# A change to a kernel

A Trainium2 kernel in raw Bass. Each change is traced through the code before it is run; then its result is given, and at the end why.

## The inputs

From the reference program:

~~~python
D_MODEL = 1024
BATCH = 1
SEQ = 256
DEPTH = 1
N_MEM = 256
EPS = 1e-5
NEG = -1e30
BIG = 1e30
N_HEADS_A = 8
N_KV_A = 2
HG_A = N_HEADS_A // N_KV_A
DH_A = 64
CMP_BLOCK = 32
CMP_STRIDE = 16
SUB_PER_CMP = CMP_BLOCK // CMP_STRIDE
SLC_BLOCK = 64
SUB_PER_SLC = SLC_BLOCK // CMP_STRIDE
N_SEL = 16
WINDOW = 512
PHI_HIDDEN = 128
Q_BLOCK = 64
N_HEADS_B = 4
DH_B = 128
CONV_K = 4
CHUNK = 64
NSA_Q = N_HEADS_A * DH_A
NSA_KV = N_KV_A * DH_A
NSA_GATES = 3 * N_HEADS_A
M_INNER = N_HEADS_B * DH_B
IN_COLS = NSA_Q + 6 * NSA_KV + NSA_GATES + 2 * M_INNER + 2 * N_HEADS_B + 2 * D_MODEL
N_HEADS_X = 4
DH_X = D_MODEL // N_HEADS_X
N_EXPERTS = 32
TOP_K = 4
D_FF = D_MODEL
SWIGLU_LIMIT = 7.0
SWIGLU_ALPHA = 1.702
MOE_BLOCK = 256
kernel_name = 'hybrid_nsa_mlstm_moe_block'
~~~

The reference program's inputs, by name, type and shape:

~~~text
x: float32 [1, 256, 1024]
mem: float32 [1, 256, 1024]
g_mix: float32 [1, 1024]
w_in: float32 [1, 1024, 4384]
pe_cmp_k: float32 [1, 32, 64]
pe_cmp_v: float32 [1, 32, 64]
w_phi1_k: float32 [1, 2048, 128]
w_phi2_k: float32 [1, 128, 64]
w_phi1_v: float32 [1, 2048, 128]
w_phi2_v: float32 [1, 128, 64]
w_conv: float32 [1, 4, 512]
b_conv: float32 [1, 512]
w_q_m: float32 [1, 4, 128, 128]
w_k_m: float32 [1, 4, 128, 128]
w_v_m: float32 [1, 4, 128, 128]
b_i: float32 [1, 4]
b_f: float32 [1, 4]
mh_gain: float32 [1, 512]
skip_m: float32 [1, 512]
w_up_a: float32 [1, 512, 1024]
w_up_b: float32 [1, 512, 1024]
w_o_mix: float32 [1, 1024, 1024]
g_x: float32 [1, 1024]
g_mem: float32 [1, 1024]
w_q_x: float32 [1, 1024, 1024]
w_k_x: float32 [1, 1024, 1024]
w_v_x: float32 [1, 1024, 1024]
w_o_x: float32 [1, 1024, 1024]
g_ffn: float32 [1, 1024]
w_router: float32 [1, 1024, 32]
b_router: float32 [1, 32]
w_gu: float32 [1, 32, 1024, 2048]
b_gu: float32 [1, 32, 2048]
w_down: float32 [1, 32, 1024, 1024]
b_down: float32 [1, 32, 1024]
g_final: float32 [1024]
~~~

## The kernel

This version passes the check below. Parts that the changes do not touch are left out, as marked.

~~~python
from contextlib import ExitStack
import concourse.bass as bass
from concourse import mybir
F32 = mybir.dt.float32
I32 = mybir.dt.int32
ALU = mybir.AluOpType
ACT = mybir.ActivationFunctionType
AX = mybir.AxisListType
P = 128
T = 256
TT = T // P
D = 1024
C = D // P
EPS = 1e-5
NEG = -1e30
HA, DA = 8, 64
PAIRS = HA // 2
# ... lines 18 to 20 left out
HM, DM = 4, 128
HX = 4
NE, TOPK = 32, 4
SLOTS = 64
# ... lines 25 to 33 left out
GB0 = GA0 + D
GW = XM0 - KW0
GCOL = GW + 2 * HM
R_MIX, R_X, R_MEM, R_FFN, R_BC, R_WC, R_GAIN, R_SKIP, R_PEK, R_PEV = 0, 8, 16, 24, 32, 36, 52, 56, 64, 96
SLOT_N = 6
SLOT_W = 4096
PIECES = ["q", "kcvs", "kwg", "xm", "phi", "op", "ga0", "ga1", "gb0", "gb1",
# ... lines 41 to 48 stand in the diff
FILL = [("ga", n) for n in range(4)] + [("gb", n) for n in range(4)] + \
# ... lines 50 to 55 stand in the diff
    for h in range(HA + 1):
        if h >= 1:
            g += [f"ta{h - 1}", f"tb{h - 1}"]
        if h < HA:
            g += [f"sc{h}_0", f"sc{h}_1"] + filler_names(h)[:1]
        if h == 1:
            g += ["mv0", "mv1", "mq0", "mq1", "mq2", "mq3"]
# ... lines 63 to 65 left out
            g += [f"mb{h - 2}", f"ms{h - 2}"]
        if h == HA:
            g += ["ty0", "ty1"]
        if h >= 2 and h % 2 == 0:
            g += [f"pv{h // 2 - 1}"]
        if h < HA:
# ... lines 72 to 83 stand in the diff
def placed_groups():
    at, uses = {}, [0] * BANKS
    for name, b in [(name, i % BANKS) for i, name in enumerate(group_order())] + ROUTING:
        at[name] = (b, uses[b])
        uses[b] += 1
    return at
AT = placed_groups()
YB = 0
GBK, UBK, XBK, ZBK = 4, 5, 6, 7
def program(nc, A, out):
    ctx = ExitStack()
    with ctx:
        def sb(name, shape, dt=F32):
            return ctx.enter_context(nc.sbuf_tensor(name, shape, dt))
        def sem(name):
            return ctx.enter_context(nc.semaphore(name))
# ... lines 100 to 106 left out
        r_tp, r_hT = r_odd[1][:, 0:2 * HM * T], r_odd[1][:, 2 * HM * T:SLOT_W]
# ... lines 108 to 110 left out
        r_ga = sb("r_ga", [P, C * T])
# ... lines 112 to 116 left out
        r_tmp = r_tp[:, 0:HM * T]
        r_p = r_tp[:, HM * T:2 * HM * T]
# ... lines 119 to 130 left out
        w2 = early(2 * DA).rearrange("p (k d) -> p k d", k=2)
# ... lines 132 to 167 left out
        x_tok = r_x[:].rearrange("p (t d) -> p t d", t=TT)
# ... lines 169 to 175 left out
        oxT = memT
        kx = r_kx[:].rearrange("p (c t) -> p c t", c=C)
        wm = r_kx[:, 0:3 * HM * DM].rearrange("p (k h e) -> p k h e", k=3, h=HM)
        sga = r_ga[:].rearrange("p (c t) -> p c t", c=C)
# ... lines 180 to 190 left out
        xm = r_xm.rearrange("p (h t) -> p h t", h=HM)
        ybT = xm
        xc = r_xc.rearrange("p (h t) -> p h t", h=HM)
        conv = r_tmp.rearrange("p (h t) -> p h t", h=HM)
        hs = r_tmp.rearrange("p (t h e) -> p t h e", t=TT, h=HM)
        blocks = r_dm[:, 0:2 * CMP_BLOCK * NCMP].rearrange("p (k g s j) -> p k g s j", k=2, g=2, s=CMP_STRIDE)
# ... lines 197 to 202 stand in the diff
        hid_rows, hidT, hid2 = r_p[:, 0:P], r_p[:, P:2 * P], r_p[:, 2 * P:3 * P]
        gelT = r_p[:, 3 * P:4 * P].rearrange("p (g k j) -> p g k j", g=2, k=2)
        pxT = r_dm[:].rearrange("p (b m t) -> p b m t", b=2, m=2)
        junk = {"mix": r_hT, "mem": r_memT, "x": r_xs, "ffn": r_xs}
        lg = r_gb[:, 0:64].rearrange("p (t e) -> p t e", t=TT)
        lgm = r_gb[:, 64:128].rearrange("p (t e) -> p t e", t=TT)
# ... lines 209 to 249 left out
        loaded = [sem(f"loaded{i}") for i in range(SLOT_N)]
        freed = [sem(f"freed{i}") for i in range(SLOT_N)]
        filled = [sem(f"filled{i}") for i in range(BANKS)]
        drained = [sem(f"drained{i}") for i in range(BANKS)]
        vrow_clear, vec_loaded, gmix_loaded = sem("vrow_clear"), sem("vec_loaded"), sem("gmix_loaded")
        x_loaded, mem_loaded = [sem(f"x_loaded{t}") for t in range(TT)], sem("mem_loaded")
        first_sq, first_root = sem("first_sq"), sem("first_root")
        small_loaded, wm_loaded, x_again, wr_loaded = sem("small_loaded"), sem("wm_loaded"), sem("x_again"), sem("wr_loaded")
        late_loaded, gfin_loaded = sem("late_loaded"), sem("gfin_loaded")
        odd_loaded = [sem(f"odd_loaded{j}") for j in range(HEADS)]
        odd_freed = [sem(f"odd_freed{j}") for j in range(HEADS)]
        consts, p_chain = sem("consts"), sem("p_chain")
        v_chain, a_chain = sem("v_chain"), sem("a_chain")
        sq_done, msq_ready = sem("sq_done"), sem("msq_ready")
        std_ready, xs_ready = sem("std_ready"), sem("xs_ready")
        gate_e, blk_ready, gelu_in = sem("gate_e"), sem("blk_ready"), sem("gelu_in")
        gelu_e, gelu_done = sem("gelu_e"), sem("gelu_done")
        fabs_ready, softp_ready = sem("fabs_ready"), sem("softp_ready")
        rows_ready, em_done = sem("rows_ready"), sem("em_done")
        conv_ready, silu_e, xc_ready = sem("conv_ready"), sem("silu_e"), sem("xc_ready")
        cm_in, cm_e, cm_done = sem("cm_in"), sem("cm_e"), sem("cm_done")
# ... lines 271 to 276 stand in the diff
        r_ovf, r_sel = sem("r_ovf"), sem("r_sel")
        place_ready, placeg_ready = sem("place_ready"), sem("placeg_ready")
        gathered, xg_ready = sem("gathered"), sem("xg_ready")
        g_limited, sig_done, h_ready = sem("g_limited"), sem("sig_done"), sem("h_ready")
        cur_ready, ht_done, hT_ready, g_chain = sem("cur_ready"), sem("ht_done"), sem("hT_ready"), sem("g_chain")
        pt_done, scat_ready = sem("pt_done"), sem("scat_ready")
        half_biased = sem("half_biased")
        yslot_ready, scattered = sem("yslot_ready"), [sem(f"scattered{t}") for t in range(TT)]
        rest_loaded = [sem(f"rest_loaded{j}") for j in range(3)]
        eps_ready, fin_std, fin_rstd = sem("eps_ready"), sem("fin_std"), sem("fin_rstd")
        out_ready, out_sem = sem("out_ready"), sem("out_sem")
        slot_of, need = {}, {}
        dmas = [0] * SLOT_N
        for n, name in enumerate(PIECES):
            s = n % SLOT_N
            dmas[s] += DMAS.get(name, 1)
            slot_of[name], need[name] = s, 16 * dmas[s]
        eslot = {name: (len(PIECES) + j) % SLOT_N for j, name in enumerate(EXPERT_PIECES)}
        def bank(name):
            return ps[:, AT[name][0], :]
        def drained_of(eng, name):
            b, turn = AT[name]
            eng.wait_ge(drained[b], turn + 1)
        def filled_of(eng, name):
            b, turn = AT[name]
            eng.wait_ge(filled[b], turn + 1)
        def is_block(i, n):
            return isinstance(i, int) and i == n
        def wslot(name, rows_, width):
            return ring[:, slot_of[name], 0:rows_ * width].rearrange("p (c n) -> p c n", c=rows_)
        phi_rows = ring[:, slot_of["phi"]].rearrange("p (k s n) -> p k s n", k=2, s=CMP_STRIDE)
# ... lines 308 to 315 left out
        def _(sp):
            x_dram = A["x"][0].rearrange("(t p) d -> p t d", p=P)
            for t in range(TT):
                sp.dma_start(x_tok[:, t], x_dram[:, t]).then_inc(x_loaded[t], 16)
            def piece(name):
                s = slot_of[name]
# ... lines 322 to 324 left out
                w8 = wslot(name, C, 512)
# ... lines 326 to 329 left out
                elif name == "kwg":
                    w = wslot(name, C, GCOL)
# ... lines 332 to 334 left out
                elif name == "phi":
                    pairs = []
                    for kind in range(2):
                        src = A["w_phi1_" + "kv"[kind]][0].rearrange("(s d) n -> d s n", d=DA)
                        for half in range(2):
                            pairs.append((phi_rows[half * DA:(half + 1) * DA, kind],
                                          src[:, half * CMP_STRIDE:(half + 1) * CMP_STRIDE]))
# ... lines 342 to 346 left out
                elif name == "ua":
                    pairs = [(wslot(name, PAIRS, D), A["w_up_a"][0].rearrange("(c p) n -> p c n", p=P))]
                elif name == "ub":
                    pairs = [(wslot(name, HM, D), A["w_up_b"][0].rearrange("(c p) n -> p c n", p=P))]
                else:
                    src = {"kx": "w_k_x", "vx": "w_v_x", "om": "w_o_mix", "qx": "w_q_x", "ox": "w_o_x"}[name[:2]]
                    a = 512 * int(name[2])
                    pairs = [(w8, cols(A[src], a, a + 512))]
                for dst, src in pairs:
                    sp.dma_start(dst, src).then_inc(loaded[s], 16)
# ... lines 357 to 361 left out
            for name, r, n in (("g_x", R_X, C), ("g_mem", R_MEM, C), ("g_ffn", R_FFN, C),
# ... lines 363 to 374 left out
            sp.dma_start(w2[:, 0], A["w_phi2_k"][0]).then_inc(small_loaded, 16)
            sp.dma_start(w2[:, 1], A["w_phi2_v"][0]).then_inc(small_loaded, 16)
# ... lines 377 to 381 left out
            def expert_piece(e, j):
                name = EXPERT_PIECES[j]
                s = eslot[name]
                if j < 4:
                    dst, src = ring[:, s].rearrange("p (k n) -> p k n", k=2), gu_dram[e, j]
                else:
                    dst, src = ring[:, s].rearrange("p (k n) -> p k n", k=4), dn_dram[e, j - 4]
                sp.dma_start(dst, src).then_inc(loaded[s], 16)
            def first_block(part):
                for j in part:
                    filled_of(sp, LAST_USE[PIECES[len(PIECES) + j - SLOT_N]])
                    expert_piece(0, j)
# ... lines 394 to 409 left out
            first_block(range(2))
            filled_of(sp, "pv3")
            odd_piece(1, 3)
            odd_half(1, 0, 0)
            filled_of(sp, "ub3")
            odd_half(1, 2, 0)
            first_block(range(2, 4))
            filled_of(sp, "sx3")
# ... lines 418 to 425 stand in the diff
            odd_half(1, 1, 1)
            even_heads(1)
            others(1)
            for p in (1, 2):
                odd_heads(p)
                others(p * 2)
# ... lines 432 to 438 left out
            def in_halves(dst, src, n, whole, rest):
                sp.dma_start(dst[:, 0:n // 2], src[:, 0:n // 2]).then_inc(whole, 16)
                sp.dma_start(dst[:, n // 2:n], src[:, n // 2:n]).then_inc(rest, 16)
# ... lines 442 to 450 left out
            in_halves(ring[:, s].rearrange("p (k n) -> p k n", k=4), dn_dram[NE - 1, 1], 4, loaded[s], rest_loaded[2])
# ... lines 452 to 462 left out
            for t in range(TT):
                for n in range(2):
                    part = slice(n * 512, (n + 1) * 512)
                    sp.wait_ge(out_ready, 2 * t + n + 1)
                    sp.dma_start(out[0, t * P:(t + 1) * P, part], x_tok[:, t, part]).then_inc(out_sem, 16)
            sp.wait_ge(out_sem, 16 * 2 * TT)
        @block.gpsimd
        def _(pool):
            count = [0]
            def link(ins):
                count[0] += 1
                ins.then_inc(p_chain, 1)
                pool.wait_ge(p_chain, count[0])
# ... lines 476 to 512 left out
        @block.scalar
        def _(act):
            count = [0]
            def link(ins):
                count[0] += 1
                ins.then_inc(a_chain, 1)
                act.wait_ge(a_chain, count[0])
# ... lines 520 to 527 stand in the diff
                nc.scalar.activation(std[:, 2 * n:2 * n + 2], msq[:, 2 * n:2 * n + 2], ACT.Sqrt).then_inc(std_ready, 1)
            def gained(name, dst, g0, n):
                filled_of(act, name)
                b, _ = AT[name]
                for j in range(2):
                    last = nc.scalar.activation(dst[:, 2 * n + j], bank(name)[:, j * T:(j + 1) * T], ACT.Copy,
                                                scale=vT[:, g0 + 2 * n + j:g0 + 2 * n + j + 1])
                last.then_inc(drained[b], 1)
            def copy(name, dst, src, func=ACT.Copy, **kw):
                filled_of(act, name)
                nc.scalar.activation(dst, src, func, **kw).then_inc(drained[AT[name][0]], 1)
# ... lines 539 to 544 left out
            nc.scalar.activation(junk["mix"][:, 0:D], x_tok[:, 0], ACT.Square, accum_out=ss[:, 0:1]).then_inc(sq_done, 1)
# ... lines 546 to 554 left out
            for half in range(2):
                for g in range(2):
                    nc.scalar.activation(kskw[half * DA:(half + 1) * DA, 1, g], bank("kwvw")[g * DA:(g + 1) * DA, 0:T],
# ... lines 558 to 563 left out
            nc.scalar.activation(gates[:].rearrange("p t h b -> p (t h b)"),
                                 gates[:].rearrange("p t h b -> p (t h b)"), ACT.Tanh, scale=0.5).then_inc(gate_e, 1)
            act.wait_ge(fabs_ready, 1)
            link(nc.scalar.activation(rows[:, 3], rows[:, 2], ACT.Exp, scale=-1.0))
            nc.scalar.activation(rows[:, 3], rows[:, 3], ACT.Ln, bias=1.0).then_inc(softp_ready, 1)
            act.wait_ge(conv_ready, 1)
            nc.scalar.activation(r_xc, r_tmp, ACT.Tanh, scale=0.5).then_inc(silu_e, 1)
            drained_of(act, "vec")
            copy("op0", so[:, 0], bank("op0"), ACT.Tanh, scale=0.5)
            act.wait_ge(gelu_in, 1)
            nc.scalar.activation(hid2, hid2, ACT.Tanh, scale=0.7978845608028654).then_inc(gelu_e, 1)
            copy("op1", so[:, 1], bank("op1"), ACT.Tanh, scale=0.5)
# ... lines 576 to 580 left out
            nc.scalar.activation(emcol, cmcol[:, 1], ACT.Exp, scale=-1.0).then_inc(em_done, 1)
            def filler(name):
                kind, n = name[:2], int(name[2])
                if kind == "ga":
                    copy(name, sga[:, 2 * n:2 * n + 2], bank(name).rearrange("p (c t) -> p c t", c=2),
                         ACT.Tanh, scale=0.5)
                elif kind == "gb":
                    copy(name, sgb[:, 2 * n:2 * n + 2], bank(name).rearrange("p (c t) -> p c t", c=2),
                         ACT.Tanh, scale=0.5)
                elif kind == "kx":
                    copy(name, kx[:, 2 * n:2 * n + 2], bank(name).rearrange("p (c t) -> p c t", c=2))
            for h in range(HA + 1):
                if h >= 1:
                    copy(f"ta{h - 1}", pT[:, (h - 1) % 2, 0], bank(f"ta{h - 1}"))
                if h < HA:
# ... lines 596 to 604 left out
                    for t in range(TT):
                        act.wait_ge(s_fac, 2 * h + t + 1)
                        for b in range(2):
                            last = nc.scalar.activation(pr[:, t, b, 0:P * (t + 1)], pr[:, t, b, 0:P * (t + 1)],
                                                        ACT.Copy, scale=fac[:, 2 * t + b:2 * t + b + 1])
                        last.then_inc(s_prob, 1)
                if h == 1:
                    for m in range(HM):
                        filled_of(act, f"mq{m}")
                        nc.scalar.activation(mqk[:, m, 0], bank(f"mq{m}")[:, 0:T], ACT.Copy)
                        nc.scalar.activation(mqk[:, m, 1], bank(f"mq{m}")[:, T:2 * T], ACT.Copy,
                                             scale=float(DM) ** -0.5).then_inc(drained[AT[f"mq{m}"][0]], 1)
                if 2 <= h <= 5:
                    m = h - 2
                    drained_of(act, f"mb{m}")
                    nc.scalar.activation(r_dm[:, (m % 2) * 512:(m % 2) * 512 + 384],
                                         r_dm[:, (m % 2) * 512:(m % 2) * 512 + 384], ACT.Exp,
                                         scale=-1.0).then_inc(dm_e, 1)
# ... lines 623 to 628 left out
                if h == HA:
                    act.dma_start(x_tok, A["x"][0].rearrange("(t p) d -> p t d", p=P)).then_inc(x_again, 16)
# ... lines 631 to 634 left out
            squares(2, "x", x_tok, "om")
# ... lines 636 to 640 left out
            copy("qx0", qx[:, 0:2], bank("qx0").rearrange("p (c t) -> p c t", c=2))
            copy("qx1", qx[:, 2:4], bank("qx1").rearrange("p (c t) -> p c t", c=2))
            def cross_exp(h):
                act.wait_ge(cx_max, h + 1)
                for t in range(TT):
                    j = 2 * (h % 2) + t
                    last = nc.scalar.activation(px[h // 2][:, j], bank(f"sx{h}")[:, t * T:(t + 1) * T], ACT.Exp,
                                                bias=nmaxx[:, 2 * h + t:2 * h + t + 1], scale=rs16[:, t:t + 1],
                                                accum_out=rsumx[:, 2 * h + t:2 * h + t + 1])
                last.then_inc(drained[AT[f"sx{h}"][0]], 1)
            def cross_scale(h):
                act.wait_ge(cx_inv, h + 1)
                for t in range(TT):
                    j = 2 * (h % 2) + t
                    last = nc.scalar.activation(px[h // 2][:, j], px[h // 2][:, j], ACT.Copy,
                                                scale=rinvx[:, 2 * h + t:2 * h + t + 1])
                last.then_inc(cx_prob, 1)
            def cross_out(h):
                copy(f"ox{h}", oxT[:, 2 * h:2 * h + 2], bank(f"ox{h}").rearrange("p (c t) -> p c t", c=2))
# ... lines 660 to 663 left out
            copy("qx3", qx[:, 6:8], bank("qx3").rearrange("p (c t) -> p c t", c=2))
# ... lines 665 to 676 left out
            squares(3, "ffn", x_tok, "ro")
# ... lines 678 to 681 left out
            def block_steps(i, last=False):
                act.wait_ge(g_limited, i + 1)
                nc.scalar.activation(sig, gact, ACT.Sigmoid, scale=1.702).then_inc(sig_done, 1)
# ... lines 685 to 701 left out
            for t in range(TT):
# ... lines 703 to 706 left out
                nc.scalar.activation(std[:, t:t + 1], ss[:, t:t + 1], ACT.Sqrt, scale=1.0 / D,
                                     bias=eps_col).then_inc(fin_std, 1)
        @block.tensor
        def _(pe):
            mm = nc.tensor.matmul
            def begin(name):
                b, turn = AT[name]
                if turn:
                    pe.wait_ge(drained[b], turn)
                return ps[:, b, :]
            def end(name, ins):
                ins.then_inc(filled[AT[name][0]], 1)
            def weights(name):
                pe.wait_ge(loaded[slot_of[name]], need[name])
            def transpose4(name, src, n):
                o = begin(name)
                for j in range(2):
                    for t in range(TT):
                        last = nc.tensor.transpose(o[:, j * T + t * P:j * T + t * P + P],
                                                   src[:, t, (2 * n + j) * P:(2 * n + j + 1) * P], ident[:])
                end(name, last)
            def feature_group(name, ws, src, kk=C, ready=None):
                o = begin(name)
                for j, w in enumerate(ws):
                    for k in range(kk):
                        if ready and j == 0:
                            ready(k)
                        last = mm(o[:, j * T:(j + 1) * T], w(k), src[:, k, :], start=(k == 0), stop=(k == kk - 1))
                return last
            def token_part(o, w, n, src, t, ready=None):
                for k in range(C):
                    if ready:
                        ready(k)
                    last = mm(o, src[:, k, t * P:(t + 1) * P], w[:, k, 0:n], start=(k == 0), stop=(k == C - 1))
                return last
            def stationary(w, j):
                return lambda k: w[:, k, j * P:(j + 1) * P]
            def chunks_of(prefix):
                return lambda k: drained_of(pe, f"{prefix}{k // 2}")
# ... lines 746 to 749 left out
            for t in range(TT):
                pe.wait_ge(x_loaded[t], 16)
                for n in range(4):
                    for j in range(2):
                        last = nc.tensor.transpose(oo[n][:, j * T + t * P:j * T + t * P + P],
                                                   x_tok[:, t, (2 * n + j) * P:(2 * n + j + 1) * P], ident[:])
# ... lines 756 to 762 left out
            weights("q")
            w = wslot("q", C, 512)
            for n in range(2):
                last = feature_group(f"q{n}", [stationary(w, 2 * n), stationary(w, 2 * n + 1)], hT, ready=chunks_of("tm"))
# ... lines 767 to 769 left out
            weights("kcvs")
            w = wslot("kcvs", C, 512)
            end("kcvc", feature_group("kcvc", [stationary(w, 0), stationary(w, 1)], hT))
            feature_group("ksvs", [stationary(w, 2)], hT)
            for t in range(TT):
                last = token_part(bank("ksvs")[:, T + t * P:T + t * P + P], w[:, :, 384:512], P, hT, t)
            end("ksvs", last)
            weights("kwg")
            w = wslot("kwg", C, GCOL)
            feature_group("kwvw", [stationary(w, 0)], hT)
            for t in range(TT):
                last = token_part(bank("kwvw")[:, T + t * P:T + t * P + P], w[:, :, P:2 * P], P, hT, t)
            end("kwvw", last)
            def narrow(name, cols_, src, ready=None):
                o = begin(name)
                for k in range(C):
                    if ready:
                        ready(k)
                    j = 32 * (k % 4)
                    last = mm(o[j:j + 32, 0:T], cols_(k), src[:, k, :], start=(k < 4), stop=(k >= 4),
                              skip_group_check=True)
                end(name, last)
            narrow("nw", lambda k: w[:, k, 2 * P:2 * P + 32], hT)
            weights("xm")
            w = wslot("xm", C, 512)
# ... lines 795 to 807 left out
            weights("phi")
# ... lines 809 to 818 left out
            weights("op")
            w = wslot("op", C, 512)
            end("op0", token_part(begin("op0"), w, 512, hT, 0))
# ... lines 822 to 824 left out
            end("op1", token_part(begin("op1"), w, 512, hT, 1))
# ... lines 826 to 828 left out
            for g in range(2):
                for half in range(2):
                    mm(o[half * DA:(half + 1) * DA, g * CW:g * CW + NCMP], w2[:, 0], gelT[:, g, 0, 0:NCMP],
                       start=True, stop=True)
            for g in range(2):
                last = mm(o[0:NCMP, 2 * CW + g * DA:2 * CW + (g + 1) * DA], gelT[:, g, 1, 0:NCMP], w2[:, 1],
# ... lines 835 to 850 left out
            for t in range(TT):
                for c in range(PAIRS):
                    for half in range(2):
                        a = (t * PAIRS + c) * CW
                        last = mm(oo[half][:, a:a + NCMP], qT[half * DA:(half + 1) * DA, c, t * P:(t + 1) * P],
                                  kcT[half * DA:(half + 1) * DA, c // 2, 0:NCMP], start=True, stop=True)
                        if t == TT - 1 and c == PAIRS - 1:
                            end(("csA", "csB")[half], last)
            def first_part(name):
                n = int(name[2])
                weights(f"vx{n // 2}")
                o, w = begin(name), wslot(f"vx{n // 2}", C, 512)
                for k in range(C // 2):
                    mm(o, memT[:, k, (n % 2) * P:(n % 2 + 1) * P], w[:, k, :], start=(k == 0), stop=False)
            def second_part(name):
                n = int(name[2])
                w = wslot(f"vx{n // 2}", C, 512)
# ... lines 868 to 871 left out
            def filler(name):
                kind, n = name[:2], int(name[2])
                half = f"{kind}{n // 2}"
                weights(half)
                w = wslot(half, C, 512)
                if kind in ("ga", "gb"):
                    src = hT
                else:
                    src = memT
                    for m in range(4):
                        drained_of(pe, f"te{m}")
                if kind == "vx":
                    last = token_part(begin(name), w, 512, memT, n % 2)
                else:
                    j = 2 * (n % 2)
                    last = feature_group(name, [stationary(w, j), stationary(w, j + 1)], src)
                end(name, last)
            for h in range(HA + 1):
# ... lines 890 to 904 left out
                if h < HA:
                    c, half, g = h // 2, h % 2, h // PAIRS
                    drained_of(pe, "ksvs")
                    drained_of(pe, "kwvw")
                    for t in range(TT):
                        o = begin(f"sc{h}_{t}")
                        n = P * (t + 1)
                        for b in range(2):
                            last = mm(o[:, b * n:(b + 1) * n], qT[half * DA:(half + 1) * DA, c, t * P:(t + 1) * P],
                                      kskw[half * DA:(half + 1) * DA, b, g, 0:n], start=True, stop=True)
                        end(f"sc{h}_{t}", last)
# ... lines 916 to 963 left out
                if h >= 2 and h % 2 == 0:
# ... lines 965 to 971 left out
                    for b in range(2):
                        for half in range(2):
                            mm(o[half * DA:(half + 1) * DA, 0:T], vsvw[:, b, 0, vg], pT[:, half, 0, b * T:(b + 1) * T],
                               start=(b == 0), stop=False)
                    for b in range(2):
                        for half in range(2):
                            mm(o[half * DA:(half + 1) * DA, P:T], vsvw[:, b, 1, vg],
                               pT[:, half, 1, b * P:(b + 1) * P], start=False, stop=False)
                    for half in range(2):
                        last = mm(o[half * DA:(half + 1) * DA, 0:T], vc[0:NCMP, g],
                                  pT[0:NCMP, half, 1, T:2 * T], start=False, stop=True)
# ... lines 983 to 988 left out
            weights("ua")
            weights("ub")
            drained_of(pe, "ty0")
            drained_of(pe, "ty1")
            for n in range(4):
                w = wslot("ub", HM, D)
                end(f"ub{n}", feature_group(f"ub{n}", [stationary(w, 2 * n), stationary(w, 2 * n + 1)], ybT, HM))
                if n == 0:
# ... lines 997 to 1025 stand in the diff
                j = 2 * (n % 2)
                end(f"qx{n}", feature_group(f"qx{n}", [stationary(w, j), stationary(w, j + 1)], hT,
                                            ready=chunks_of("tx")))
            def cross_scores(h):
                drained_of(pe, f"qx{h}")
                o = begin(f"sx{h}")
                for t in range(TT):
# ... lines 1033 to 1044 left out
            def cross_values(h):
                drained_of(pe, f"pt{h}")
                o = begin(f"ox{h}")
# ... lines 1048 to 1051 left out
                end(f"ox{h}", last)
# ... lines 1053 to 1058 left out
            cross_query(2)
            cross_scores(1)
            cross_query(3)
            cross_scores(2)
            cross_turn(0)
            cross_scores(3)
            for h in range(1, HX):
# ... lines 1066 to 1072 stand in the diff
                mm(ps[:, b, :], ident[:], x_tok[:, t, n * 512:(n + 1) * 512], start=True, stop=False,
                   skip_group_check=True)
            residual_start(0, 0)
            residual_start(0, 1)
            pe.wait_ge(wr_loaded, 16)
            narrow("rw", lambda k: wr[:, k, :], hT, chunks_of("tf"))
            residual_start(1, 0)
# ... lines 1080 to 1086 left out
            o = begin("slot")
            mm(o[:, 0:NE], strict[:, 0:P], mask[:, 0], start=True, stop=True)
            mm(o[:, NE:2 * NE], strict[:, P:T], mask[:, 0], start=True, stop=False)
            end("slot", mm(o[:, NE:2 * NE], strict[:, 0:P], mask[:, 1], start=False, stop=True))
# ... lines 1091 to 1103 left out
            def scatter():
                for t in range(TT):
                    for n in range(2):
                        half = slice(n * SLOTS, (n + 1) * SLOTS)
                        last = mm(ps[:, YB + 2 * t + n, :], scat[half, t * P:(t + 1) * P], y_slot[half, :],
                                  start=False, stop=False, skip_group_check=True)
                    last.then_inc(scattered[t], 1)
            def halves(bk, stationary_, moving, start, stop):
                for n in range(2):
                    last = mm(ps[n * SLOTS:(n + 1) * SLOTS, bk, :], stationary_, moving(n), start=start, stop=stop,
                              skip_group_check=True)
# ... lines 1115 to 1148 left out
            def down_biases():
                drained_of(pe, "cnt")
                for half in range(2):
                    if half:
                        pe.wait_ge(half_biased, 4)
                    for t in range(TT):
                        for n in range(2):
                            strip = slice((2 * n + half) * NE, (2 * n + half + 1) * NE)
                            mm(ps[:, YB + 2 * t + n, half * T:(half + 1) * T], gateT4[strip, t * P:(t + 1) * P],
                               bdn_rows[strip, :], start=False, stop=False, skip_group_check=True).then_inc(half_biased, 1)
# ... lines 1159 to 1161 left out
            def piece_rows(j, uses, odd):
# ... lines 1163 to 1166 left out
                pe.wait_ge(loaded[s], uses * 16 + (16 * dmas[s] + 16))
                w = ring[:, s].rearrange("p (k n) -> p k n", k=2 if j < 4 else 4)
                return lambda k, a: w[:, k, a:a + 512]
            def biases():
                for b in range(2):
                    for n in range(2):
                        q = 2 * b + n
                        mm(ps[n * SLOTS:(n + 1) * SLOTS, GBK + b, :], cur[q * NE:(q + 1) * NE, :],
                           bgu_rows[q * NE:(q + 1) * NE, :], start=True, stop=False, skip_group_check=True)
# ... lines 1176 to 1270 left out
            drained_of(pe, "slot")
# ... lines 1272 to 1289 left out
        def _(dve):
            count = [0]
            V = nc.vector
            def link(ins):
                count[0] += 1
                ins.then_inc(v_chain, 1)
                dve.wait_ge(v_chain, count[0])
            def drain(name, ins):
                ins.then_inc(drained[AT[name][0]], 1)
            def norm(n, src, dst):
# ... lines 1300 to 1304 left out
                for t in range(TT if dst is not None else 0):
                    V.tensor_scalar(dst[:, t], src[:, t], rstd[:, 2 * n + t:2 * n + t + 1], None, ALU.mult)\
                        .then_inc(xs_ready, 1)
            def gained(name, dst, g0, n):
                filled_of(dve, name)
                g = vT[:, g0 + 2 * n:g0 + 2 * n + 2].unsqueeze(2).broadcast_to([P, 2, T])
                drain(name, V.tensor_tensor(dst[:, 2 * n:2 * n + 2],
# ... lines 1312 to 1316 left out
            V.scalar_tensor_tensor(out=junk["mix"][:, D:2 * D], in0=x_tok[:, 1], scalar=1.0, in1=x_tok[:, 1],
                                   op0=ALU.mult, op1=ALU.mult, accum_out=ss[:, 1:2]).then_inc(first_sq, 1)
            filled_of(dve, "gmix")
            drain("gmix", V.tensor_copy(vT[:, 0:C], bank("gmix")[:, 0:C]))
# ... lines 1321 to 1327 left out
            for n in range(4):
# ... lines 1329 to 1332 left out
                drain(f"tm{n}", last)
# ... lines 1334 to 1337 left out
            drain("vec", V.tensor_copy(vT[:, C:P], bank("vec")[:, C:P]))
            drained_of(dve, "vec")
            filled_of(dve, "ksvs")
            for half in range(2):
                for g in range(2):
                    V.tensor_copy(kskw[half * DA:(half + 1) * DA, 0, g], bank("ksvs")[g * DA:(g + 1) * DA, 0:T])
            drain("ksvs", V.tensor_copy(vsvw[:, 0], bank("ksvs")[:, T:2 * T].rearrange("p (t e) -> p t e", t=TT)))
            drained_of(dve, "kcvc")
            for kind, r in ((0, R_PEK), (1, R_PEV)):
                sub = kcvc[:, kind].rearrange("p (j s) -> p s j", s=CMP_STRIDE)
                for g in range(2):
                    rows_ = slice(g * DA, (g + 1) * DA)
                    for half in range(2):
                        s0 = half * CMP_STRIDE
                        pe_b = vT[rows_, r + s0:r + s0 + CMP_STRIDE].unsqueeze(2).broadcast_to([DA, CMP_STRIDE, NCMP])
                        last = V.tensor_tensor(blocks[half * DA:(half + 1) * DA, kind, g],
                                               sub[rows_, :, half:half + NCMP], pe_b, ALU.add)
# ... lines 1355 to 1357 left out
            drain("gn", V.tensor_copy(gflat, bank("gn")[:, 0:2 * 24]))
# ... lines 1359 to 1361 left out
            drain("if", V.tensor_copy(rows[:, 1], bank("if")[32:32 + HM, T:2 * T]))
# ... lines 1363 to 1367 left out
            drain("xm1", V.tensor_copy(xm[:, 2:4], bank("xm1").rearrange("p (c t) -> p c t", c=2)))
# ... lines 1369 to 1380 left out
            for g in range(2):
# ... lines 1382 to 1386 left out
                drain(name, last)
# ... lines 1388 to 1390 left out
            link(V.scalar_tensor_tensor(out=rows[:, 1], in0=rows[:, 1], scalar=0.0, in1=rows[:, 3], op0=ALU.min,
                                        op1=ALU.subtract))
            link(V.tensor_tensor_scan(rows[:, 4], ones[0:HM], rows[:, 1], 0.0, ALU.mult, ALU.add))
            link(V.tensor_tensor(rows[:, 5], rows[:, 0], rows[:, 4], ALU.subtract))
# ... lines 1395 to 1400 left out
            drain("cmpT", V.tensor_copy(hidT, bank("cmpT")[:, 0:P]))
# ... lines 1402 to 1410 left out
            drain("cmp2", V.tensor_copy(vc[0:NCMP], bank("cmp2")[0:NCMP, 2 * CW:2 * CW + P]
# ... lines 1412 to 1414 left out
            for g in range(2):
# ... lines 1416 to 1423 left out
                drain(name, last)
# ... lines 1425 to 1428 left out
            V.tensor_tensor(valid, valid, cst.unsqueeze(2).broadcast_to([P, TT * HA, NCMP]), ALU.subtract)\
# ... lines 1430 to 1441 left out
            drain("mt", V.tensor_copy(cmcol, bank("mt")[:, 0:16].rearrange("p (k t h) -> p k t h", k=2, t=TT)))
# ... lines 1443 to 1446 left out
            def filler(name):
                kind, n = name[:2], int(name[2])
                if kind == "vx":
                    filled_of(dve, name)
                    drain(name, V.tensor_copy(vx[:, n % 2, (n // 2) * 512:(n // 2) * 512 + 512], bank(name)))
            for h in range(HA + 1):
                if h >= 1:
# ... lines 1454 to 1456 left out
                    drain(f"tb{m}", V.tensor_copy(pT[0:NCMP, m % 2, 1, T:2 * T], bank(f"tb{m}")[0:NCMP, T:2 * T]))
                if h < HA:
                    for t in range(TT):
                        name, n = f"sc{h}_{t}", P * (t + 1)
                        filled_of(dve, name)
                        m = causal[:, T - n:T].unsqueeze(1).broadcast_to([P, 2, n])
                        drain(name, V.scalar_tensor_tensor(
# ... lines 1464 to 1475 left out
                if h == 1:
                    for t in range(TT):
                        filled_of(dve, f"mv{t}")
                        drain(f"mv{t}", V.tensor_copy(mv[:, t, :, 0:DM], bank(f"mv{t}").rearrange("p (h e) -> p h e", h=HM)))
                if 3 <= h <= 6:
# ... lines 1481 to 1494 left out
                    drain(name, last)
                if 2 <= h <= 5:
# ... lines 1497 to 1501 left out
                    V.tensor_scalar(dm[:, m % 2, 0], bank(name)[:, 0:T], cmcol[:, 0, 0, m:m + 1], 0.0,
                                    ALU.subtract, ALU.max)
                    drain(name, V.tensor_scalar(dm[:, m % 2, 1, 0:P], bank(name)[:, P:T], cmcol[:, 0, 1, m:m + 1],
                                                0.0, ALU.subtract, ALU.max))
# ... lines 1506 to 1511 left out
                    drain(name, V.tensor_tensor(flat, flat, bank(name)[:, 0:384], ALU.mult))
                if h == 6:
# ... lines 1514 to 1517 left out
                    link(V.tensor_tensor(h3, h3, hsum.unsqueeze(2).broadcast_to([P, TT * HM, DM]), ALU.subtract))
# ... lines 1519 to 1534 left out
            for n in range(2):
# ... lines 1536 to 1540 left out
                drain(f"ty{n}", last)
            for n in range(4):
                for name, g in ((f"ub{n}", sgb), (f"ua{n}", sga)):
                    filled_of(dve, name)
                    drained_of(dve, f"g{name[1]}{n}")
                    drain(name, V.scalar_tensor_tensor(
                        out=g[:, 2 * n:2 * n + 2], in0=g[:, 2 * n:2 * n + 2], scalar=1.0,
                        in1=bank(name).rearrange("p (c t) -> p c t", c=2), op0=ALU.add, op1=ALU.mult))
# ... lines 1549 to 1570 stand in the diff
                name = f"sx{h}"
                j = slice(2 * h, 2 * h + 2)
                filled_of(dve, name)
                link(V.tensor_reduce(nmaxx[:, j], bank(name).rearrange("p (t m) -> p t m", t=TT), AX.X, ALU.max,
                                     negate=True))
                V.tensor_tensor(nmaxx[:, j], nmaxx[:, j], rs16, ALU.mult).then_inc(cx_max, 1)
# ... lines 1577 to 1579 left out
            def cross_turned(h):
                filled_of(dve, f"pt{h}")
                drain(f"pt{h}", V.tensor_copy(pxT[:, h % 2], bank(f"pt{h}").rearrange("p (m t) -> p m t", m=2)))
# ... lines 1583 to 1585 left out
            cross_inv(1)
            cross_max(2)
            cross_inv(2)
            cross_turned(0)
            cross_max(3)
            cross_inv(3)
            for h in range(1, HX):
# ... lines 1593 to 1599 stand in the diff
            dve.wait_ge(consts, 3)
            pick_expert(0)
            filled_of(dve, "rw")
            drain("rw", V.tensor_copy(rw4, bank("rw")[:, 0:T]))
            filled_of(dve, "rt")
            for t in range(TT):
                last = V.scalar_tensor_tensor(out=lg[:, t], in0=bank("rt")[:, t * NE:(t + 1) * NE],
                                              scalar=rstd[:, 6 + t:7 + t], in1=brow, op0=ALU.mult, op1=ALU.add)
            drain("rt", last)
# ... lines 1609 to 1626 left out
            filled_of(dve, "slot")
            own = pos_b[:, :, 0:NE]
            link(V.scalar_tensor_tensor(out=own, in0=bank("slot")[:, 0:2 * NE].rearrange("p (t e) -> p t e", t=TT),
                                        scalar=1024.0, in1=mask, op0=ALU.add, op1=ALU.mult))
            drain("slot", V.tensor_scalar(own, own, -1024.0, None, ALU.add))
            drained_of(dve, "slot")
# ... lines 1633 to 1647 left out
            def further_blocks():
# ... lines 1649 to 1652 left out
                drain("pos", V.tensor_scalar(posT, posT, -1024.0, None, ALU.add))
                filled_of(dve, "cnt")
                V.tensor_copy(gateT4, bank("cnt")[:, 0:T])
                drain("cnt", V.tensor_copy(cnt, bank("cnt")[0:NE, T:T + 1]))
# ... lines 1657 to 1664 left out
                drain("rank", V.tensor_copy(rank, bank("rank")[0:NE, 0:MORE]))
# ... lines 1666 to 1682 left out
                drain("meta", V.tensor_copy(cnt_i[:, 0:17], metas[:, 0:17]))
                filled_of(dve, "blk")
                V.tensor_copy(pos_b[:, :, more], bank("blk")[:, 0:32].rearrange("p (t b) -> p t b", t=TT))
                drain("blk", V.tensor_copy(gate_b[:, :, more], bank("blk")[:, 32:64].rearrange("p (t b) -> p t b", t=TT)))
# ... lines 1687 to 1754 left out
            for t in range(TT):
# ... lines 1756 to 1758 left out
                for n in range(2):
                    part = slice(n * 512, (n + 1) * 512)
                    V.scalar_tensor_tensor(out=x_tok[:, t, part], in0=ps[:, YB + 2 * t + n, :], scalar=rstd[:, t:t + 1],
                                           in1=gfin[:, part], op0=ALU.mult, op1=ALU.mult).then_inc(out_ready, 1)
# ... lines 1763 to 1781 left out
~~~

## The check

Each version is built for the chip and then run in the instruction-level simulator with its race detector on. The run must end, and the outputs must be finite and agree with the reference within bounds. A version can fail by a data race, a semaphore race, a deadlock, NaN or inf, wrong values, a read of memory that it has not written, or a refusal by the build. The simulator fills memory that was never written with NaN and refuses most reads of bytes that still belong to an earlier tile.

## Change 1, to the kernel above

~~~diff
--- before.py
+++ after.py
@@ -41,8 +41,8 @@
           "kx0", "kx1", "vx0", "vx1", "ua", "ub", "om0", "om1", "qx0", "qx1", "ox0", "ox1"]
 LAST_USE = {"q": "q1", "kcvs": "ksvs", "kwg": "nw", "xm": "xm1", "phi": "cmpB", "op": "op1",
             "ga0": "ga1", "ga1": "ga3", "gb0": "gb1", "gb1": "gb3", "kx0": "kx1", "kx1": "kx3", "vx0": "vx1",
-            "vx1": "vx3", "ua": "ua3", "ub": "ua3", "om0": "om0_1", "om1": "om1_1", "qx0": "qx1", "qx1": "qx3",
-            "ox0": "ro0_1", "ox1": "ro1_1"}
+            "vx1": "vx3", "ua": "ua3", "ub": "ua3", "om0": "omP5", "om1": "omP4", "qx0": "qx1", "qx1": "qx3",
+            "ox0": "roP5", "ox1": "roP4"}
 DMAS = {"kwg": 2, "phi": 4}
 EXPERT_PIECES = ["gu0", "gu1", "gu2", "gu3", "dn0", "dn1"]
 HEADS = 5
@@ -50,6 +50,9 @@
        [("kx", n) for n in range(4)] + [("vx", n) for n in range(4)]
 def filler_names(step):
     return [f"{k}{n}" for k, n in FILL[2 * step:2 * step + 2]]
+SEVEN = (1, 2, 3, 6, 7, 5, 4)
+ADDED_TO = {1: ((0, 1), (0, 0), (1, 0), (1, 1)), 2: ((0, 1),), 3: ((0, 0),), 6: ((0, 0), (1, 0), (1, 1)),
+            7: ((1, 0), (1, 1)), 5: ((0, 0), (1, 0)), 4: ((1, 1),)}
 def group_order():
     g = ["gmix", "tm0", "tm1", "tm2", "tm3", "rb", "q0", "q1", "vec", "kcvc", "ksvs", "kwvw", "nw", "xm0", "gn", "if", "xm1",
          "cmpA", "cmpB", "op0", "cmpT", "op1", "cmp2", "te0", "te1", "te2", "te3", "mt", "csA", "csB"]
@@ -72,12 +75,12 @@
             g += filler_names(h)[1:]
     for n in range(4):
         g += [f"ub{n}", f"ua{n}"]
-    g += ["om0_0", "om0_1", "om1_0", "tx0", "tx1", "om1_1", "tx2", "tx3"]
+    g += [f"omP{n}" for n in SEVEN] + ["tx0", "tx1", "tx2", "tx3"]
     g += ["qx0", "qx1", "sx0", "qx2", "sx1", "qx3", "sx2", "pt0", "sx3"]
     for h in range(1, HX):
         g += [f"pt{h}", f"ox{h - 1}"]
     g += [f"ox{HX - 1}"]
-    g += ["ro0_0", "ro0_1", "ro1_0", "tf0", "tf1", "ro1_1", "tf2", "tf3"]
+    g += [f"roP{n}" for n in SEVEN] + ["tf0", "tf1", "tf2", "tf3"]
     return g
 BANKS = 8
 ROUTING = [("rw", 7), ("rt", 5), ("slot", 4), ("pos", 7), ("cnt", 6), ("rank", 7), ("meta", 6), ("blk", 7)]
@@ -197,6 +200,7 @@
         dm = r_dm[:].rearrange("p (b s t) -> p b s t", b=2, s=2)
         px = [r_p.rearrange("p (t m) -> p t m", t=4), r_tmp.rearrange("p (t m) -> p t m", t=4)]
         wr = r_kx[:, 1536:1536 + C * NE].rearrange("p (c e) -> p c e", c=C)
+        sums = r_tp.rearrange("p (s k t) -> p s k t", s=4, k=4)
         nar4 = r_p[:, 512:768]
         root_row = r_dm[:, 0:T]
         rw4 = r_dm[:, 512:768]
@@ -271,6 +275,7 @@
         s_max, s_exp = sem("s_max"), sem("s_exp")
         s_fac, s_prob = sem("s_fac"), sem("s_prob")
         dm_e, var_ready, lstd_ready = sem("dm_e"), sem("var_ready"), sem("lstd_ready")
+        sums_ready = sem("sums_ready")
         hn_ready, merged_ready = sem("hn_ready"), sem("merged_ready")
         cx_max, cx_inv, cx_prob = sem("cx_max"), sem("cx_inv"), sem("cx_prob")
         r_top, r_exp, r_gate, r_mask = sem("r_top"), sem("r_exp"), sem("r_gate"), sem("r_mask")
@@ -418,8 +423,10 @@
             odd_piece(1, 4)
             filled_of(sp, "ox3")
             odd_half(1, 0, 1)
+            first_block(range(4, 5))
+            filled_of(sp, "roP5")
             odd_half(1, 1, 0)
-            first_block(range(4, 6))
+            first_block(range(5, 6))
             sp.wait_ge(sq_done, 7)
             odd_half(1, 2, 1)
             filled_of(sp, "rt")
@@ -520,8 +527,7 @@
             def squares(n, name, src, prefix=None):
                 for t in range(TT):
                     if prefix:
-                        drained_of(act, f"{prefix}0_{t}")
-                        drained_of(act, f"{prefix}1_{t}")
+                        drained_of(act, f"{prefix}P{(5, 4)[t]}")
                     nc.scalar.activation(junk[name][:, t * D:(t + 1) * D], src[:, t], ACT.Square,
                                          accum_out=ss[:, 2 * n + t:2 * n + t + 1]).then_inc(sq_done, 1)
                 act.wait_ge(msq_ready, n + 1)
@@ -997,29 +1003,47 @@
                     drained_of(pe, "pv3")
                 w = wslot("ua", PAIRS, D)
                 end(f"ua{n}", feature_group(f"ua{n}", [stationary(w, 2 * n), stationary(w, 2 * n + 1)], yaT, PAIRS))
-            def token_group(prefix, piece_name, src, n, t, ready):
-                weights(f"{piece_name}{n}")
-                name = f"{prefix}{n}_{t}"
-                end(name, token_part(begin(name), wslot(f"{piece_name}{n}", C, 512), 512, src, t, ready))
-            def project_and_turn(prefix, piece_name, src, turned, ready):
-                token_group(prefix, piece_name, src, 0, 0, ready)
-                token_group(prefix, piece_name, src, 0, 1, ready)
-                token_group(prefix, piece_name, src, 1, 0, ready)
-                drained_of(pe, f"{prefix}0_0")
-                drained_of(pe, f"{prefix}0_1")
+            def project_and_turn(prefix, piece_name, src, turned, ready, turn):
+                w1, w2 = wslot(f"{piece_name}1", C, 512), wslot(f"{piece_name}0", C, 512)
+                def product(n, lhs, rhs, part=range(4)):
+                    o = begin(f"{prefix}P{n}") if part[0] == 0 else bank(f"{prefix}P{n}")
+                    for k in part:
+                        last = mm(o, lhs(k), rhs[:, k], start=(k == 0), stop=(k == 3), skip_group_check=True)
+                    if part[-1] == 3:
+                        end(f"{prefix}P{n}", last)
+                def upper_left(k):
+                    ready(k)
+                    return src[:, k, 0:P]
+                def upper_right(k):
+                    ready(4 + k)
+                    return src[:, 4 + k, 0:P]
+                weights(f"{piece_name}1")
+                product(1, upper_left, w1[:, 0:4])
+                product(2, upper_right, w1[:, 4:8])
+                weights(f"{piece_name}0")
+                pe.wait_ge(sums_ready, 5 * turn + 1)
+                product(3, lambda k: sums[:, 3, k], w2[:, 4:8])
+                pe.wait_ge(sums_ready, 5 * turn + 3)
+                product(6, lambda k: sums[:, 1, k], w1[:, 0:4])
+                product(7, lambda k: sums[:, 2, k], w2[:, 0:4])
+                pe.wait_ge(sums_ready, 5 * turn + 4)
+                product(5, lambda k: sums[:, 0, k], w2[:, 4:8])
+                pe.wait_ge(sums_ready, 5 * turn + 5)
+                product(4, lambda k: src[:, 4 + k, P:2 * P], w1[:, 4:8], range(2))
+                drained_of(pe, f"{prefix}P5")
                 transpose4(f"{turned}0", x_tok, 0)
                 transpose4(f"{turned}1", x_tok, 1)
-                token_group(prefix, piece_name, src, 1, 1, ready)
+                product(4, lambda k: src[:, 4 + k, P:2 * P], w1[:, 4:8], range(2, 4))
                 oo = [begin(f"{turned}2"), begin(f"{turned}3")]
                 for t in range(TT):
-                    drained_of(pe, f"{prefix}1_{t}")
+                    drained_of(pe, f"{prefix}P{(2, 4)[t]}")
                     for n in range(2):
                         for j in range(2):
                             last = nc.tensor.transpose(oo[n][:, j * T + t * P:j * T + t * P + P],
                                                        x_tok[:, t, (4 + 2 * n + j) * P:(5 + 2 * n + j) * P], ident[:])
                         if t == TT - 1:
                             end(f"{turned}{2 + n}", last)
-            project_and_turn("om", "om", sga, "tx", lambda k: pe.wait_ge(merged_ready, k // 2 + 1))
+            project_and_turn("om", "om", sga, "tx", lambda k: pe.wait_ge(merged_ready, k // 2 + 1), 0)
             def cross_query(n):
                 weights(f"qx{n // 2}")
                 w = wslot(f"qx{n // 2}", C, 512)
@@ -1066,7 +1090,7 @@
                 cross_turn(h)
                 cross_values(h - 1)
             cross_values(HX - 1)
-            project_and_turn("ro", "ox", oxT, "tf", chunks_of("ox"))
+            project_and_turn("ro", "ox", oxT, "tf", chunks_of("ox"), 1)
             def residual_start(t, n):
                 b = YB + 2 * t + n
                 drained_of(pe, [name for name in AT if AT[name][0] == b][-1])
@@ -1549,22 +1573,46 @@
                 drained_of(dve, f"ua{n}")
                 V.tensor_tensor(sga[:, 2 * n:2 * n + 2], sga[:, 2 * n:2 * n + 2], sgb[:, 2 * n:2 * n + 2], ALU.add)\
                     .then_inc(merged_ready, 1)
-            def residual(prefix, n, t, scale):
-                name = f"{prefix}{n}_{t}"
-                filled_of(dve, name)
-                xv = x_tok[:, t, n * 512:(n + 1) * 512]
-                drain(name, V.scalar_tensor_tensor(out=xv, in0=bank(name), scalar=scale, in1=xv, op0=ALU.mult,
-                                                   op1=ALU.add))
-            def residual_and_turned(prefix, scale, turned, g0):
-                for n, t in ((0, 0), (0, 1), (1, 0)):
-                    residual(prefix, n, t, scale)
+            def residual_and_turned(prefix, piece_name, src, scale, turned, g0, turn):
+                w1, w2 = wslot(f"{piece_name}1", C, 512), wslot(f"{piece_name}0", C, 512)
+                b11, b21, b12, b22 = w1[:, 0:4], w1[:, 4:8], w2[:, 0:4], w2[:, 4:8]
+                a11, a12, a21, a22 = (src[:, k:k + 4, t:t + P] for t in (0, P) for k in (0, 4))
+                def product_added(n):
+                    name = f"{prefix}P{n}"
+                    filled_of(dve, name)
+                    for t, half in ADDED_TO[n]:
+                        xv = x_tok[:, t, half * 512:(half + 1) * 512]
+                        last = V.scalar_tensor_tensor(out=xv, in0=bank(name), scalar=scale, in1=xv, op0=ALU.mult, op1=ALU.add)
+                    drain(name, last)
+                    drained_of(dve, name)
+                link(V.tensor_tensor(sums[:, 0], a21, a22, ALU.add))
+                V.tensor_tensor(sums[:, 2], a11, a21, ALU.subtract)
+                link(V.tensor_tensor(sums[:, 1], sums[:, 0], a11, ALU.subtract))
+                V.tensor_tensor(sums[:, 3], a12, sums[:, 1], ALU.subtract).then_inc(sums_ready, 1)
+                for slot in (f"{piece_name}0", f"{piece_name}1"):
+                    dve.wait_ge(loaded[slot_of[slot]], need[slot])
+                V.tensor_tensor(b12, b22, b12, ALU.subtract).then_inc(sums_ready, 1)
+                dve.wait_ge(sums_ready, 5 * turn + 2)
+                filled_of(dve, f"{prefix}P1")
+                V.tensor_tensor(b11, b12, b11, ALU.add).then_inc(sums_ready, 1)
+                dve.wait_ge(sums_ready, 5 * turn + 3)
+                product_added(1)
+                product_added(2)
+                filled_of(dve, f"{prefix}P3")
+                V.tensor_tensor(b22, b22, b11, ALU.subtract).then_inc(sums_ready, 1)
+                product_added(3)
+                product_added(6)
+                V.tensor_tensor(b21, b21, b11, ALU.subtract).then_inc(sums_ready, 1)
+                product_added(7)
+                product_added(5)
                 gained(f"{turned}0", hT, g0, 0)
                 gained(f"{turned}1", hT, g0, 1)
-                residual(prefix, 1, 1, scale)
+                product_added(4)
                 gained(f"{turned}2", hT, g0, 2)
                 gained(f"{turned}3", hT, g0, 3)
             dve.wait_ge(x_again, 16)
-            residual_and_turned("om", 0.5, "tx", R_X)
+            dve.wait_ge(merged_ready, 4)
+            residual_and_turned("om", "om", sga, 0.5, "tx", R_X, 0)
             norm(2, None, None)
             link(V.tensor_scalar(rs16, rstd[:, 4:6], float(2 * P) ** -0.5, None, ALU.mult))
             def cross_max(h):
@@ -1593,7 +1641,8 @@
                 if h >= 2:
                     filled_of(dve, f"ox{h - 2}")
                 cross_turned(h)
-            residual_and_turned("ro", 1.0, "tf", R_FFN)
+            drained_of(dve, "ox3")
+            residual_and_turned("ro", "ox", oxT, 1.0, "tf", R_FFN, 1)
             norm(3, None, None)
             def pick_expert(i):
                 V.tensor_copy(cur, blksel4[:, bass.ds(i, 1)].broadcast_to([P, SLOTS])).then_inc(cur_ready, 1)
~~~

### Trace

1. Hunks in order.
- `LAST_USE`: om0/om1/ox0/ox1 now end at `omP5`, `omP4`, `roP5`, `roP4`.
- `SEVEN`, `ADDED_TO`: seven products and the (token tile, half) quarters each is added to.
- `group_order`: seven product groups plus four turned groups per projection, eleven instead of eight.
- `sums`: [128, 4, 4, 128] view over `r_tp`.
- `sums_ready`: new semaphore.
- SP: expert piece 4, then a wait on `roP5`, then `odd_half(1, 1, 0)`, then piece 5.
- ACT `squares`: waits on P5 for t=0, P4 for t=1.
- PE `project_and_turn`: seven half-depth products, P4 split around two transposes.
- DVE `residual_and_turned`: sums, in-place weight changes, additions to `x_tok`; new waits `merged_ready` 4 and `drained` of ox3.

2. Is the algebra right? `w1` is piece 1 (output half 1) and `w2` piece 0 (half 0). The generator gives a11=(rows 0-3, tokens 0-127), a12=(4-7, 0-127), a21=(0-3, 128-255), a22=(4-7, 128-255). Sums: s0=a21+a22, s1=s0-a11, s2=a11-a21, s3=a12-s1. Weights in place: b12'=b22-b12; b11'=b22-b12+b11; b22'=b22-b11'=b12-b11; b21'=b21-b11'. Expanding the quarters:
- (0,1): P1+P2 = a11·b11+a12·b21. Correct.
- (0,0): P1+P3+P6+P5. With s3=a12-s1, P3+P6 = a12·b22+s1·(b11'-b22) = a12·b22-s1·(b12-b11). P5 adds s0·(b12-b11), and s0-s1=a11, so the total is a11·b11+a12·b22+a11·(b12-b11) = a11·b12+a12·b22. Correct.
- (1,0): P1+P6+P7+P5, the standard a21·b12+a22·b22.
- (1,1): P1+P6+P7+P4. P4 uses b21-b11', the negated usual factor, so adding is the right sign.
`ADDED_TO` lists exactly these terms.

3. Are PE operands taken at the right version? P1 reads b11 and P2 b21 unchanged. P3 reads `w2[:, 4:8]` at `sums_ready` 1. DVE overwrites b22 only after `filled_of(dve, f"{prefix}P3")`, so P3 sees the old b22. b11 is overwritten after `filled` P1. P6 waits for 3 (b11'), P7 follows it (b12' was 2), P5 waits for 4 (b22'), P4 for 5 (b21'). b21 is overwritten after `product_added(2)` waited for `filled` P2. The second turn waits for 6, 8, 9, 10. Only DVE increments this semaphore, five per turn, so no wait has an alternative increment.

4. DVE read-after-write needs a wait or an explicit drain, because the Trainium skill's Vector page warns that the drain between ops does not make such a read safe. `x_tok` additions repeat on the same quarters across products; `drained_of(dve, name)` after each product orders them. Inside one product the quarters are disjoint.

5. Could the two queues wait on each other? DVE issues sums and b12' without needing a product, then waits for P1. PE issues P1, P2, and P3 after 1. DVE gives 3 after P1; PE runs P6, P7. DVE gives 4 after P3; PE runs P5. DVE adds P3 and P6, gives 5; PE runs two matmuls of P4, waits for drained P5, which DVE reaches after adding P7. PE then turns tx0/tx1, DVE gains both, PE finishes P4 (k=2,3), DVE adds it. No cycle appears.

6. Banks. With P1 at bank b (mod 8), the order is P1 b, P2 b+1, P3 b+2, P6 b+3, P7 b+4, P5 b+5, P4 b+6, tx0 b+7, tx1 b, tx2 b+1, tx3 b+2. P4 is open while tx0 and tx1 are transposed, but those use b+7 and b; `first_mm` clears only its own bank, so P4's partial sum survives. Its second part has `start=(k == 0)` false for k=2,3 and takes `bank(...)`, so no second begin is counted. Earlier users of the eight banks are ub0..ua3 for om, all drained by DVE before its sums; for ro they are sx3, pt1, ox0, pt2, ox1, pt3, ox2, ox3, the last drained by ACT. After om, qx0 meets P6's bank, qx1 P7's, sx0 P5's, qx2 P4's: all drained. `residual_start` looks up the last user of each of banks 0-3 from `AT`, so it follows the shift, and `rw` goes through `begin`.

7. Are transposes and squares early? Half 0 ends with P5 for both tokens, and PE waits for drained P5. Half 1, token 0 ends with P2, token 1 with P4; `(2, 4)[t]` matches. ACT's t=0 square waits for P5, which lies after P2 on DVE; the remaining P4 writes only (1,1). t=1 waits for P4.

8. Does `sums` overlap live bytes? 4·4·128 = 2048 columns, exactly `r_tp` = `r_odd[1][:, 0:2048]`; `hT` is the other half, so `gained` does not touch it. First turn: `hs` in `r_tmp` was read by the ty transposes, whose banks DVE has drained; in `r_p`, `gelT` was used at cmp2 and the hidden rows before it. Some mLSTM lines at h=6 are left out, but DVE has by then waited for ua3 and the ga/gb drains. ACT writes `px` in the same bytes only after `cx_max`, later than filled sx0 and hence than P5. Second turn: `px` is read by the pt transposes, and `cross_turned(3)` waited for pt3.

9. SP also loads this region: `odd_half(1, 1, 0)` presumably fills `r_odd[1]`'s first half; its body is left out. Its former point, after ox3, would collide with `sums`. It now follows `filled_of(sp, "roP5")`, and P5 is the last PE product reading `sums`, with DVE's reads earlier still. P4 reads `src` and `w1` only.

10. Ring slots. `first_block` for j=0 waits for omP5, j=1 for omP4, j=4 for roP5, j=5 for roP4. DVE's last `w2` access is b22' (threshold 4, before P5); its last `w1` access is b21' (threshold 5, before P4). A DMA into either slot is thus behind both PE and DVE. DVE itself waits for `loaded` of both pieces before changing them. Before it issues omP5, PE needs no load that SP holds behind omP5.

11. Source readiness on DVE: `merged_ready` 4 covers all of `sga`; drained ox3 covers `oxT`, since the ACT copies ox0..ox3 sit earlier in the same FIFO. All elementwise operands have at most one PSUM input and SBUF operands start at partition 0. Local `w2` shadows the phi weight only inside the new functions. Rounding grows slightly in fp32, which could matter only for a very close router choice.

12. Weighing: no fault was found. The riskiest access is the SP load against `sums` in `r_tp`, closed by `filled_of(sp, "roP5")`; next is the in-place b22 update, closed by `filled` P3. The residue is unseen aliases of `r_p` and unseen references to old group names. The forecast is that the version passes.

Verdict before the run: it passes the check (chance of passing: 83 in 100).

### Result

The version passed the check. It also gave the right result on a Trainium2 chip.

## Why change 1 passed

A near version failed with a data race:

~~~text
RaceCondition: Single-core race (core 0)
READ(r_ga) without proper synchronization with prior op WRITE(r_ga) which is DVE instruction #241, but this READ is only synchronized with DVE instructions through #240.
Prior Instruction I-4318 : DVE TensorTensor wait:S[drained5]>=14 out=[dt.float32@r_ga_set+1536:[[2048, 128], [1, 512]]] in=[dt.float32@r_ga_set+1536:[[2048, 128], [1, 512]], dt.float32@r_gbx_set+1536:[[5768, 128], [1, 512]]] op=AluOpType.add  update:S[merged_ready]++1
[cut]
~~~

From that version to this one:

~~~diff
--- before.py
+++ after.py
@@ -1612,4 +1612,5 @@
                 gained(f"{turned}3", hT, g0, 3)
             dve.wait_ge(x_again, 16)
+            dve.wait_ge(merged_ready, 4)
             residual_and_turned("om", "om", sga, 0.5, "tx", R_X, 0)
             norm(2, None, None)
~~~

The easiest place to break is the step from `sga` to the new sums on one engine. The fourth merge add, `V.tensor_tensor(sga[:, 2 * n:2 * n + 2], ...)` with n = 3, writes `r_ga` columns 1536 to 2047. The first new DVE op, `V.tensor_tensor(sums[:, 0], a21, a22, ALU.add)`, reads `a22`, which is chunks 4 to 7, so it includes part of those columns. Only waits stand between them.

The near version had `dve.wait_ge(x_again, 16)` there, which counts the x reload and says nothing about the add. Its message names the n = 3 add as DVE #241, reading and writing `r_ga_set+1536` and adding to `merged_ready`, and says the READ was synchronized only through #240. The reader is not printed; it is likely that first sum. The added `dve.wait_ge(merged_ready, 4)` closes it: four adds give one increment each, and nothing else printed increments it.

The deciding rule stands on the Trainium skill's Vector page and in the message: DVE queue order and the drain between ops do not make a same-engine read of a fresh write safe, and a completion semaphore does. Before the change only PE read `sga` afterwards, behind `merged_ready` waits. In the second turn `oxT` is written by ACT and guarded by `drained_of(dve, "ox3")`.

The trace in hindsight. The forecast was right. Step 11 holds the deciding check: "`merged_ready` 4 covers all of `sga`", although it gives it one clause and does not tie it to the same-engine rule quoted in step 4, nor name the n = 3 add. The recounts agree: quarters in step 2, thresholds 6, 8, 9, 10 in step 3, bank offsets in step 6, 2048 columns in step 8. Step 9 rested on a guess about the left-out body of `odd_half`, and step 8 on left-out lines at h = 6. The pass settles the doubts about aliases of `r_p` and about router rounding for the tested inputs.

To carry over. When a change makes the Vector engine read a buffer that it has itself just written and that previously only another engine read, find, before the first read, a wait that covers that last write (its own semaphore count or that of a later Vector instruction) or an explicit drain; a neighbouring wait on an event that does not follow the write's completion, such as the x reload here, does not serve.
